# A change to a kernel

A Trainium2 kernel in Tile. Each change is traced through the code before it is run; then its result is given, and at the end why.

## The inputs

From the reference program:

~~~python
D_MODEL = 1024
BATCH = 1
SEQ = 1024
DEPTH = 2
N_META = 16
ATT_HEAD_DIM = 64
ATT_HEADS = D_MODEL // ATT_HEAD_DIM
ATT_KV_HEADS = ATT_HEADS // 8
ATT_WIDTH = ATT_HEADS * ATT_HEAD_DIM
ATT_KV_WIDTH = ATT_KV_HEADS * ATT_HEAD_DIM
WINDOW = 128
ATT_BLOCK = 128
ROT_DIM = ATT_HEAD_DIM // 4
ROPE_THETA = 500000.0
M_HEADS = 4
M_V_DIM = D_MODEL // M_HEADS
M_QK_DIM = M_V_DIM // 2
M_WIDTH = M_HEADS * M_V_DIM
M_QK_WIDTH = M_HEADS * M_QK_DIM
CHUNK = 64
CONV_K = 4
MIX_WIDTH = ATT_WIDTH + M_WIDTH
SPLIT_SIZES = (ATT_WIDTH, ATT_KV_WIDTH, ATT_KV_WIDTH, ATT_WIDTH,
               M_QK_WIDTH, M_QK_WIDTH, M_WIDTH, M_HEADS, M_HEADS, M_WIDTH, M_WIDTH)
IN_WIDTH = sum(SPLIT_SIZES)
EPS = 1e-6
NEG = -1e30
kernel_name = "hymba_swa_sink_mlstm_hybrid"
_drawn_inputs = setup_inputs
def setup_inputs(seed: int = 0) -> dict:
    key = jax.random.key(seed)
    ks = jax.random.split(key, 13)
    f32 = jnp.float32
    n = lambda k, shape, s: jax.random.normal(k, shape, f32) * s
    return {
        "x": n(ks[0], (BATCH, SEQ, D_MODEL), 1.0),
        "meta": n(ks[1], (N_META, D_MODEL), 1.0),
        "norm_g": 1.0 + n(ks[2], (DEPTH, D_MODEL), 0.02),
        "w_in": n(ks[3], (DEPTH, D_MODEL, IN_WIDTH), D_MODEL ** -0.5),
        "attn_q_norm_g": 1.0 + n(ks[4], (DEPTH, ATT_HEAD_DIM), 0.02),
        "attn_k_norm_g": 1.0 + n(ks[5], (DEPTH, ATT_HEAD_DIM), 0.02),
        "attn_sink": n(ks[6], (DEPTH, ATT_HEADS), 0.5),
        "mlstm_conv_w": n(ks[7], (DEPTH, CONV_K, 2 * M_QK_WIDTH), CONV_K ** -0.5),
        "mlstm_conv_b": n(ks[8], (DEPTH, 2 * M_QK_WIDTH), 0.02),
        "mlstm_b_i": n(ks[9], (DEPTH, M_HEADS), 0.1),
        "mlstm_b_f": jnp.linspace(3.0, 6.0, M_HEADS, dtype=f32)[None, :] + n(ks[10], (DEPTH, M_HEADS), 0.1),
        "mlstm_out_norm_g": 1.0 + n(ks[11], (DEPTH, M_WIDTH), 0.02),
        "w_out": n(ks[12], (DEPTH, MIX_WIDTH, D_MODEL), 0.5 * MIX_WIDTH ** -0.5),
    }
def setup_inputs(seed=0):
    import zlib
    import numpy as np
    out = dict(_drawn_inputs(seed))
    spreads = {}
    factors = {'norm_g': 8.0,
     'attn_q_norm_g': 8.0,
     'attn_k_norm_g': 8.0,
     'attn_sink': 8.0,
     'mlstm_conv_b': 48.505,
     'mlstm_b_i': 64.0,
     'mlstm_out_norm_g': 8.0}
    for name, (base, spread) in spreads.items():
        noise = np.random.default_rng([zlib.crc32(name.encode()), seed]).standard_normal(out[name].shape)
        drawn = base * np.exp(spread * noise) if base else spread * noise
        out[name] = __import__('jax').numpy.asarray(drawn.astype(out[name].dtype))
    for name, factor in factors.items():
        out[name] = (out[name] * factor).astype(out[name].dtype)
    return out
~~~

## The kernel

This version passes the check below. Parts that the changes do not touch are left out, as marked.

~~~python
import math
from contextlib import ExitStack
import numpy as np
import concourse.bacc as bacc
import concourse.bass as bass
import concourse.tile as tile
from concourse import mybir
from concourse.bass_utils import run_bass_kernel_spmd
F32 = mybir.dt.float32
F32R = mybir.dt.float32r
U32 = mybir.dt.uint32
AF = mybir.ActivationFunctionType
ALU = mybir.AluOpType
N_META, SEQ, D = 16, 1024, 1024
L = N_META + SEQ
DEPTH = 2
HEADS, KV, DH = 16, 2, 64
MH, MQK, MV = 4, 128, 256
EPS = 1e-6
# ... lines 20 to 22 left out
C_AQ, C_AK, C_AG, C_MQ, C_MK, C_MV, C_MI, C_MO, C_MG = (
    0, 1024, 1280, 2304, 2816, 3328, 4352, 4360, 5384)
TT = [(0, 16)] + [(16 + 128 * i, 128) for i in range(8)]
CH = [(0, 272, range(0, 3)), (272, 384, range(3, 6)), (656, 384, range(6, 9))]
NR = 36
UW = 1152
NPAIR = 8
def _tables():
# ... lines 31 to 35 left out
    for t, (t0, n) in enumerate(TT):
# ... lines 37 to 42 left out
    cst[:, 128:164] = -0.5
    for r in range(64):
        cst[r, 164 + r // 16 % 2] = 1.0
    return {
        "kcs": kcs.reshape(128, 144),
        "mask": np.concatenate([k <= q, k > q], axis=1).astype(f),
        "cst": cst,
        "tri": np.where(q <= k, 0.0, NEG).astype(f),
# ... lines 51 to 60 stand in the diff
    sm = ctx.enter_context(tc.tile_pool(name="small", bufs=1))
    up = ctx.enter_context(tc.tile_pool(name="units", bufs=16))
    tp_ = ctx.enter_context(tc.tile_pool(name="t384", bufs=5))
    ptp = ctx.enter_context(tc.tile_pool(name="p512", bufs=4))
    wkp = ctx.enter_context(tc.tile_pool(name="work", bufs=5))
    rawp = ctx.enter_context(tc.tile_pool(name="raw", bufs=2))
    dr = ctx.enter_context(tc.tile_pool(name="scratch", bufs=1, space=bass.MemoryType.DRAM))
    pj = ctx.enter_context(tc.tile_pool(name="pj", bufs=2, space=PS))
# ... lines 69 to 71 left out
    def banks(*pools):
        stage[0].close()
        stage[0] = ExitStack()
        for name, n in pools:
            bp[name] = stage[0].enter_context(
                tc.tile_pool(name=name, bufs=n, space=PS, reuse_waits="tile"))
# ... lines 78 to 81 left out
    H = big.tile([128, 16, L], F32R, name="H")
# ... lines 83 to 87 left out
    spool = dr.tile([16, 128, L], F32, name="spool")
    class Rot:
        def __init__(self, views):
            self.v, self.i = views, 0
# ... lines 92 to 95 left out
    def unit(dt=F32):
        return up.tile([128, UW], dt, name="u")
    def t384(n=384):
        return tp_.tile([128, 384], F32, name="t")[:, :n]
    def p512(dt, n=512):
        return ptp.tile([128, 516], dt, name="p512")[:, :n]
    def w1k(dt=F32):
        return wkp.tile([128, 272], dt, name="w1k")
    cst = cp.tile([128, 166], F32, name="cst")
    sy.dma_start(cst, I["cst"])
    ident = cst[:, 0:128]
    nhalf = cst[:, 128:164]
# ... lines 108 to 115 left out
    def wpair(segs, kt, raw=None):
        eng = gp if raw is None else ve
        if raw is None:
            raw = rawp.tile([128, 2, 264], F32, name="raw")
        pair = RING[:, ring_i[0] % NPAIR]
        ring_i[0] += 1
        o = 0
        for src, c0, n in segs:
            sy.dma_start(raw[:, :, o:o + n],
# ... lines 125 to 132 stand in the diff
        ps = [wpair([(w, c, n) for c, n in segs], 2 * i, raws[i]) for i in range(4)]
        return [(ps[k // 2][:, 0, k % 2], ps[k // 2][:, 1, k % 2]) for k in range(8)]
    def wout(l, k, c0, i):
        raw = rawp.tile([128, 2, 264], F32, name="raw").rearrange("p a b -> p (a b)")[:, 0:512]
        pair = RING[:, ring_i[0] % NPAIR]
        ring_i[0] += 1
        sy.dma_start(raw, I["w_out"][l][k * 128:(k + 1) * 128, c0:c0 + 512])
        hi, lo = [pair[:, a].rearrange("p a b -> p (a b)")[:, 0:512] for a in range(2)]
        sc.activation(hi, raw, AF.Copy)
        (ve if i % 3 == 2 else gp).tensor_tensor(lo, raw, hi, op=ALU.subtract)
        return hi, lo
    def mm3(out, pairs):
        n = len(pairs) * 3
        i = 0
        for (ah, al), (bh, bl) in pairs:
            for a, b in ((ah, bh), (ah, bl), (al, bh)):
                pin(pe.matmul(out, a, b, start=(i == 0), stop=(i == n - 1)))
                i += 1
    def fold(ps, n):
        a = w1k()
        sc.activation(a[:16, :n], ps[32:48, :n], AF.Copy)
        ve.tensor_tensor(a[:16, :n], ps[:16, :n], a[:16, :n], op=ALU.add)
        return a
    def projT(wg, co, t0, n):
        ps = bank("pj")
        mm3(ps[:, :n], [((wh[:, co:co + 128], wl[:, co:co + 128]),
                         (H[:, k, t0:t0 + n], H[:, 8 + k, t0:t0 + n]))
                        for k, (wh, wl) in enumerate(wg)])
        return ps
    def projN(wg, t, ncol):
        t0, p = TT[t]
        ps = bank("pj")
        if t == 0:
            for i, ws in enumerate(wg):
                for k, w in enumerate(ws):
                    pin(pe.matmul(ps[:48, :ncol], HM[:, i, :], w[:, 0:ncol],
                              start=(i + k == 0), stop=(i == 7 and k == 1)))
            return fold(ps, ncol)
        mm3(ps[:p, :ncol], [((H[:, k, t0:t0 + p], H[:, 8 + k, t0:t0 + p]),
                             (wh[:, 0:ncol], wl[:, 0:ncol]))
                            for k, (wh, wl) in enumerate(wg)])
        return ps
    def mm3_parts(out, pairs, parts):
        n = len(pairs)
        def part(a, e):
            for k in range(a, e):
                (ah, al), (bh, bl) = pairs[k]()
                for i, (x, y) in enumerate(((ah, bh), (ah, bl), (al, bh))):
                    pin(pe.matmul(out(), x, y, start=(k + i == 0), stop=(k == n - 1 and i == 2)))
        return [lambda a=n * i // parts, e=n * (i + 1) // parts: part(a, e) for i in range(parts)]
    def chain(tasks, f):
        last = tasks[-1]
        return tasks[:-1] + [lambda: (last(), f())]
    def projT_parts(wgf, co, t0, n, done):
        box = []
        def out():
            if not box:
                box.append(bank("pj"))
# ... lines 191 to 196 left out
    def projN_parts(wgf, ts, ncol, done):
# ... lines 198 to 201 left out
        def dst(i, p):
            if not box:
                box.append(bank("pj"))
            return box[0][:p, ncol * i:ncol * i + ncol]
        def pair(k, t0, p):
            wh, wl = wgf()[k]
            return (H[:, k, t0:t0 + p], H[:, 8 + k, t0:t0 + p]), (wh[:, 0:ncol], wl[:, 0:ncol])
        for i, t in enumerate(ts):
            t0, p = TT[t]
            out += mm3_parts(lambda i=i, p=p: dst(i, p), [lambda k=k, t0=t0, p=p: pair(k, t0, p) for k in range(8)], 3)
        return chain(out, lambda: done(box[0]))
    def weave(fg, bg):
# ... lines 214 to 222 stand in the diff
        v = sm.tile([128, 2], F32, name="nv", bufs=2)
        ve.tensor_reduce(v[:p, 0:1], ssq_ap, axis=mybir.AxisListType.X, op=ALU.add)
        ve.tensor_scalar(v[:p, 0:1], v[:p, 0:1], 1.0 / D, EPS, ALU.mult, ALU.add)
        gp.tensor_tensor(v[:p, 1:2], v[:p, 0:1], nhalf[:p, 0:1], op=ALU.pow)
        for g in range(2):
            if gbc is None:
                ve.tensor_scalar(xh[g][:p, :], xh[g][:p, :], v[:p, 1:2], None, ALU.mult)
            for i in range(2 if gbc is not None else 0):
                xs = xh[g][:p, 256 * i:256 * i + 256]
                ve.scalar_tensor_tensor(xs, xs, v[:p, 1:2], gbc[2 * g + i][:p, 0:256], ALU.mult, ALU.mult)
            ps = bank("pt")
            for k in range(4):
                pin(pe.transpose(ps[:, k * p:(k + 1) * p], xh[g][:p, k * 128:(k + 1) * 128], ident[:p, :p]))
            src = ps[:, 0:4 * p].rearrange("p (k t) -> p k t", k=4)
            hi = H[:, 4 * g:4 * g + 4, t0:t0 + p]
            sc.activation(hi, src, AF.Copy)
            ve.tensor_tensor(H[:, 8 + 4 * g:12 + 4 * g, t0:t0 + p], src, hi, op=ALU.subtract)
# ... lines 240 to 243 left out
    def load_g(l):
        out = []
        for i in range(4):
            g = w1k()
            sy.dma_start(g[:, 0:256], I["norm_g"][l, 256 * i:256 * i + 256].partition_broadcast(128))
            out.append(g)
        return out
    def load_tile(t):
        t0, p = TT[t]
        xt = unit()
        sy.dma_start(xt[:p, 0:D], I["meta"] if t == 0 else I["x"][t0 - 16:t0 + 112, :])
        return xt
    def first_norm(t, xt, G):
        t0, p = TT[t]
        st = sm.tile([128, 2], F32, name="nst", bufs=2)
        xg = []
        for i in range(2):
            j = bank("pss") if i else bank("po")
            sc.activation(j[:p, :], xt[:p, 512 * i:512 * i + 512], AF.Square, accum_out=st[:p, i:i + 1])
            y = p512(F32)
# ... lines 264 to 268 left out
    gb = cp.tile([128, 2, 8], F32, name="gb")
# ... lines 270 to 292 left out
    for l in range(DEPTH):
        last = l == DEPTH - 1
        first_q = 1 if last else 0
        Ks = [unit(F32R) for _ in range(2)]
        AV = unit(F32R)[:, 0:896].rearrange("p (t c) -> p t c", t=7)
        DV = unit(F32R)[:, 0:896].rearrange("p (t c) -> p t c", t=7)
        VM = sm.tile([128, 2, 2, 128], F32R, name="VM")
        KR = unit()[:, :].rearrange("p (t c) -> p t c", t=9)
        VR = unit()[:, :].rearrange("p (t c) -> p t c", t=9)
        KT = unit()[:, :].rearrange("p (a c) -> p a c", a=8)
        SS = []
        blk = [0, 0]
        def k_chain(kg, ta, tb):
            nt = tb - ta
            X = unit()
# ... lines 308 to 312 left out
            sq, rk = ssk[:, 0, 0:2 * nt], ssk[:, 1, 0:2 * nt]
            ve.tensor_reduce(sq, KQ.rearrange("p (a c) -> p a c", c=64), axis=mybir.AxisListType.X, op=ALU.add)
            ve.tensor_scalar(sq, sq, 1.0 / DH, EPS, ALU.mult, ALU.add)
            gp.tensor_tensor(rk, sq, nhalf[:, 0:2 * nt], op=ALU.pow)
            k4 = kr.rearrange("p t (v c) -> p t v c", v=2)
            shp = [128, nt, 2, 64]
            ve.tensor_tensor(k4, k4, rk.rearrange("p (t v c) -> p t v c", t=nt, c=1).to_broadcast(shp), op=ALU.mult)
            ve.tensor_tensor(k4, k4, kg[:, 0:64].rearrange("p (a b c) -> p a b c", a=1, b=1).to_broadcast(shp),
                             op=ALU.mult)
            rope(ve, k4, X[:, 640:1152], [kcs[:, 0, ta:tb], kcs[:, 1, ta:tb]] * 2, nt, 2)
            k5 = k4[:, :, :, 16:64]
            ve.tensor_tensor(k5, k5, kg[:, 80:128].rearrange("p (a b c) -> p a b c", a=1, b=1)
                             .to_broadcast([128, nt, 2, 48]), op=ALU.mult)
        def rope(eng, x4, tmp, cs, nt, nh):
            n = nt * nh * 8
            p = x4.shape[0]
            tm = [tmp[:p, n * i:n * i + n].rearrange("p (t v c) -> p t v c", t=nt, v=nh) for i in range(2)]
            cb = [c.rearrange("p t (v c) -> p t v c", v=1).to_broadcast([p, nt, nh, 8]) for c in cs]
            x1, x2 = x4[:, :, :, 0:8], x4[:, :, :, 8:16]
            eng.tensor_tensor(tm[0], x2, cb[1], op=ALU.mult)
            eng.tensor_tensor(tm[1], x1, cb[3], op=ALU.mult)
            eng.tensor_tensor(x1, x1, cb[0], op=ALU.mult)
            eng.tensor_tensor(x2, x2, cb[2], op=ALU.mult)
            eng.tensor_tensor(x1, x1, tm[0], op=ALU.subtract)
            eng.tensor_tensor(x2, x2, tm[1], op=ALU.add)
        def k_turn(g):
            if g == 0:
                ps = bank("po")
                pin(pe.transpose(ps[:, 0:16], KR[:16, 0, :], ident[:16, :16]))
                sc.activation(KT[:, :, 0:16], ps[:, 0:16].rearrange("p (a c) -> p a c", a=1)
                              .to_broadcast([128, 8, 16]), AF.Copy)
            ps = bank("pt")
            for i in range(4):
                pin(pe.transpose(ps[:, 128 * i:128 * i + 128], KR[:, 4 * g + 1 + i, :], ident))
            sc.activation(KT[:, 4 * g:4 * g + 4, 16:144], ps[:, 0:512].rearrange("p (a c) -> p a c", a=4), AF.Copy)
        def k_stacks(kv, g, i):
            s0 = 64 * kv
            src = KT[s0:s0 + 64, 4 * g:4 * g + 4].rearrange("p a c -> p (a c)")
# ... lines 351 to 357 stand in the diff
                sc.activation(T[:, :, 0:64], src, AF.Copy)
                eng.tensor_tensor(T[:, :, 64:128], src, T[:, :, 0:64], op=ALU.subtract)
            a, e = (1, 5) if g == 0 else (5, 8)
            put(AV[:, a - 1:e - 1], VR[:, a:e, w], gp)
            a, e = (2, 5) if g == 0 else (5, 9)
            d = w1k()[:, 0:64 * (e - a)].rearrange("p (t c) -> p t c", c=64)
            gp.tensor_tensor(d, VR[:, a:e, w], VR[:, a - 1:e - 1, w], op=ALU.subtract)
            put(DV[:, a - 2:e - 2], d, gp)
        def v_meta():
            x = w1k()[0:64, 0:128]
            for i in range(4):
                sy.dma_start(x[16 * i:16 * i + 16], VR[:16, 0])
            vs = x.rearrange("p (v c) -> p v c", v=2)
            for h in range(2):
                hi, lo = [VM[0:64, :, h, c:c + 64] for c in (0, 64)]
                sc.activation(hi, vs, AF.Copy, scale=hrow[0:64, h:h + 1])
                ve.scalar_tensor_tensor(lo, vs, hrow[0:64, h:h + 1], hi, ALU.mult, ALU.subtract)
        def kv_tasks():
            if l == 0:
                xt = {0: load_tile(0)}
                G = unit()
                sy.dma_start(G[:, 0:D], I["norm_g"][0].partition_broadcast(128))
                xt[1], xt[2] = load_tile(1), load_tile(2)
            if l == 0:
                ws = [unit() for _ in range(2)]
                wg = wgroup(l, [(C_AK, 256)],
                            [ws[i // 2][:, 528 * (i % 2):528 * (i % 2) + 528].rearrange("p (a b) -> p a b", a=2)
                             for i in range(4)])
            else:
                wg = wgroup(l, [(C_AK, 256)])
            if l == 0:
# ... lines 389 to 391 left out
                sy.dma_start(mask, I["mask"])
                sy.dma_start(kcs.rearrange("p a b c -> p (a b c)"), I["kcs"])
                parameters()
                for t in range(2):
                    first_norm(t, xt[t], G)
            kg = w1k()
            sy.dma_start(kg[:, 0:64], I["attn_k_norm_g"][l].partition_broadcast(128))
# ... lines 399 to 406 left out
            for t, (t0, p) in enumerate(TT):
# ... lines 408 to 411 left out
                sc.activation(VR[:p, t, :], ps[:p, 128:256], AF.Copy, scale=0.5)
# ... lines 413 to 419 left out
        def q_tasks(m, wgf, st):
            def scale(eng, x4, r):
                p, nt = x4.shape[0], x4.shape[1]
                eng.tensor_tensor(x4, x4, r.rearrange("p t (v c) -> p t v c", c=1).to_broadcast([p, nt, 4, 64]),
                                  op=ALU.mult)
            def turn(eng, x4, a, T, part):
                p, nt = x4.shape[0], x4.shape[1]
                T = T[:p, 0:64 * nt].rearrange("p (t v c) -> p t v c", t=nt, v=4)
                tb = qrt[:p, a:a + nt].rearrange("p t (v c) -> p t v c", v=1).to_broadcast([p, nt, 4, 32])
                if part == 0:
                    for i in range(2):
                        eng.tensor_tensor(T[:, :, :, 8 * i:8 * i + 8], x4[:, :, :, 8 - 8 * i:16 - 8 * i],
                                          tb[:, :, :, 16 + 8 * i:24 + 8 * i], op=ALU.mult)
                else:
                    x = x4[:, :, :, 0:16]
                    eng.tensor_tensor(x, x, tb[:, :, :, 0:16], op=ALU.mult)
                    eng.tensor_tensor(x, x, T, op=ALU.add)
            def finish(ts, ps):
                t, n = ts[-1], 256 * len(ts)
                p = TT[t][1]
                if ts[0] in (first_q, 1, 5):
                    st["X", t > 4] = unit()
                    if "ss" not in st or t > 4:
                        st["T"] = t384()
                        st["ss"] = sm.tile([128, 2, 5, 4], F32, name="ssq_", bufs=2)
                    if t == 0:
                        st["XM"] = w1k()[:16, 0:256]
                ss = st["ss"]
                i = (ts[0] - 1) % 4 if t else 4
                x = st["XM"] if t == 0 else st["X", t > 4][:, 256 * i:256 * i + n]
                sq = t384(256)[:p] if t == 0 else ps[:p, 0:n]
                sc.activation(x, ps[:p, 0:n], AF.Copy)
# ... lines 452 to 466 stand in the diff
                st["post", t > 4] = ([lambda i=i: scale(ve, x4[:, 2 * i:2 * i + 2], ss[:, 1, 2 * i:2 * i + 2])
                                                for i in range(2)] +
                                     [lambda i=i: turn(ve, x4, t - 3, T, i) for i in range(2)])
            tl = ([[0]] if first_q == 0 else []) + [[1, 2], [3, 4], [5, 6], [7, 8]]
            return [x for ts in tl for x in projN_parts(wgf, ts, 256, lambda ps, ts=ts: finish(ts, ps))]
        def q_post(st, half):
            return [lambda i=i: st["post", half][i]() for i in range(4)]
        def q_put(Q, ps, n):
# ... lines 475 to 482 stand in the diff
            return A[j]["Q", g]
        def q_stacks(j, g, tag="pj"):
            c0 = 128 * (j % 2)
            U = q_unit(j, g)
            ps = bank(tag)
            X = A[j]["q"]["X", g == 1]
            for i in range(4):
                pin(pe.transpose(ps[:, 128 * i:128 * i + 128], X[:, 256 * i + c0:256 * i + c0 + 128], ident))
            q_put(U[:, 0:1024], ps, 512)
        def q_meta_turn(j, ps):
            c0 = 128 * (j % 2)
            pin(pe.transpose(ps, A[j]["q"]["XM"][:, c0:c0 + 128], ident[:16, :16]))
        def q_meta(j, ps):
            q_meta_turn(j, ps)
            q_put(q_unit(j, 0)[:, 1024:1056], ps, 16)
        def g_tasks(j, wgf, co, st):
            def chunk_parts(c):
                a, n, _ = CH[c]
                e = a + n
                a = N_META if (c == 0 and last) else a
                def finish(ps):
                    if c == 0:
# ... lines 505 to 511 stand in the diff
            gp.tensor_tensor(y[:, a:e], y[:, a:e], g, op=ALU.mult)
            if k < 14:
                sy.dma_start(spool[k, :, a:e], y[:, a:e])
        def cols(S, o, step, n):
            return bass.AP(tensor=S.tensor, offset=o, ap=[[1024, 128], [step, 2], [1, n]])
        def att_tasks(j, st):
            kv = j // 4
            live = {}
            def s1(b):
                t0, p = TT[b]
                S = SS[blk[0] % 2]
                blk[0] += 1
                k0, kn, o = (0, 16, 128) if b == 0 else (0, 144, 128) if b == 1 else (16 + (b - 2) * 144, 272, 0)
                for h in range(2):
                    U = st["Q", b > 4]
                    i = (b - 1) % 4
                    lq = U[:, 1024 + 16 * h:1040 + 16 * h] if b == 0 else U[:, 512 * h + 128 * i:512 * h + 128 * i + 128]
                    for i in range(2):
                        pin(pe.matmul(S[:p, h, o + 2 - 2 * h:o + 2 - 2 * h + kn], lq, Ks[i][:, k0:k0 + kn],
                                  start=(i == 0), stop=(i == 1)))
                if st.setdefault("S", 0) < 2:
                    ve.tensor_copy(cols(S, 1, 783, 1), snk[:, l, 2 * j:2 * j + 2].rearrange("p (h c) -> p h c", c=1))
                st["S"] += 1
                band = cols(S, 2, 654, 128)
                if b == 0:
                    ve.memset(band[:p], NEG)
                    mk = mask[:p, 128:144].bitcast(U32).rearrange("p (a c) -> p a c", a=1).to_broadcast([p, 2, 16])
                    ve.copy_predicated(cols(S, 130, 510, 16)[:p], mk,
                                       neg[:p].rearrange("p (a c) -> p a c", a=1).to_broadcast([p, 2, 16]))
                else:
                    if b == 1:
                        ve.memset(cols(S, 2, 510, 128), NEG)
                    ve.copy_predicated(band, mask.bitcast(U32).rearrange("p (h c) -> p h c", h=2),
                                       cols(S, 146, 366, 128))
                mx = sm.tile([128, 3, 2], F32, name="mx", bufs=4)
# ... lines 547 to 565 stand in the diff
                pin(pe.transpose(tm, P[:p, 129:161], ident[:p, :p]))
                if b > 0:
                    for h in range(2):
                        pin(pe.transpose(X[:, 128 * h:128 * h + 128], P[:, 1 + 160 * h:129 + 160 * h], ident))
                metas = b == 5 and j < 7 and first_q == 0
                if metas:
                    q_meta_turn(j + 1, X[:, 384:400])
# ... lines 573 to 587 stand in the diff
                if b > 0:
                    for i in range(2):
                        pin(pe.matmul(O, AV[:, max(b - 2, 0)], HL[:, 256 * i:256 * i + 256], start=(i == 0), stop=False))
                live[b] = pm, OW, O
            def s4(b):
                t0, p = TT[b]
                pm, OW, O = live.pop(b)
                G = st["G"]
                prods = [(VM[:, kv, h, :], pm[:, 0:p], O[:, p * h:p * h + p]) for h in range(2)]
                if b > 1:
                    prods += [(DV[:, b - 2], OW[:, c:c + 256], O) for c in (0, 256)]
                for i, (V, R, o) in enumerate(prods):
# ... lines 600 to 614 stand in the diff
        AC = sm.tile([128, NR], F32, name="AC")
        LNS = -0.5 * math.log(MQK)
        def gates(GR):
            zf = GT[:, 1].rearrange("p t h -> p (t h)")
            li = GT[:, 0].rearrange("p t h -> p (t h)")
            e = sm.tile([128, NR], F32, name="ge")
            lf = sm.tile([128, NR], F32, name="glf")
            sc.activation(e, zf, AF.Abs)
            sc.activation(e, e, AF.Exp, scale=-1.0)
            sc.activation(e, e, AF.Ln, bias=1.0)
            ve.scalar_tensor_tensor(lf, zf, 0.0, e, ALU.min, ALU.subtract)
            ps = bank("po")
            pin(pe.transpose(ps[:NR, 0:128], li, ident))
            pin(pe.transpose(ps[:NR, 128:256], lf, ident))
            LF, B, U, CU, T4, nMt = [GR[:NR, 128 * i:128 * i + 128] for i in range(6)]
            ve.tensor_copy(LF, ps[:NR, 128:256])
            ve.tensor_tensor_scan(B, LF, LF, 0.0, ALU.add, ALU.bypass)
            ve.tensor_tensor(U, ps[:NR, 0:128], B, op=ALU.subtract)
            ve.tensor_tensor_scan(CU, U, U, -3e38, ALU.max, ALU.max)
            p1 = bank("po")
            pin(pe.transpose(p1[0:1, 0:NR], CU[:, 127:128], ident[:NR, :NR]))
            pin(pe.transpose(p1[0:1, 64:64 + NR], B[:, 127:128], ident[:NR, :NR]))
# ... lines 637 to 640 left out
            for h in range(4):
                ve.tensor_tensor_scan(rw[:, 2, 1:9, h], rw[:, 0, 0:8, h], rw[:, 1, 0:8, h], 0.0,
                                      ALU.max, ALU.add)
            p2 = bank("po")
            pin(pe.matmul(p2[:NR, 0:1], rw[:, 2].rearrange("p t h -> p (t h)"), ident[0:1, 0:1],
# ... lines 646 to 648 left out
            ve.tensor_scalar(nMt, CU, cols[:, 0:1], -1.0, ALU.max, ALU.mult)
            ve.tensor_scalar(cols[:, 1:2], nMt[:, 127:128], LNS, None, ALU.add)
            ve.tensor_tensor(T4, nMt, B, op=ALU.subtract)
            sy.dma_start(em[l], nMt)
            sc.activation(LF, nMt, AF.Exp, bias=cols[:, 0:1])
            sc.activation(T4, T4, AF.Exp)
            sc.activation(CU, U, AF.Exp, bias=cols[:, 1:2])
            ve.tensor_scalar(U, U, LNS, None, ALU.add)
            sc.activation(cols[:, 2:3], nMt[:, 127:128], AF.Exp, bias=cols[:, 0:1])
            p3 = bank("po")
            for i, src in enumerate((LF, T4, CU, U)):
                pin(pe.transpose(p3[:, 64 * i:64 * i + NR], src, ident[:NR, :NR]))
            ve.tensor_copy(TK, p3[:, 0:256].rearrange("p (a r) -> p a r", a=4)[:, :, 0:NR])
            p4 = bank("po")
            pin(pe.matmul(p4[:, 0:NR], cols[:, 2:3].to_broadcast([NR, 128]), ident[:NR, :NR],
                      start=True, stop=True))
            ve.tensor_copy(AC, p4[:, 0:NR])
        def v_units(st):
# ... lines 667 to 669 left out
            Vu = [unit()[:, 0:1032].rearrange("p (t c) -> p t c", t=4) for _ in range(2)]
            st["V"] = lambda t: Vm if t == 0 else Vu[(t - 1) // 4][:, (t - 1) % 4]
            for T in [Vm[:, :]] + [u[:, t, :] for u in Vu for t in range(4)]:
                ve.memset(T[:, 256:257], 1.0)
                ve.memset(T[:, 257:258], 0.0)
        def v_tasks(h, wgf, st):
            def tile_task(t):
# ... lines 677 to 680 left out
                sc.activation(st["V"](t)[:p, 0:256], ps[:p, 0:256], AF.Copy)
            return [lambda t=t: tile_task(t) for t in range(9)]
        def v_parts(h, wgf, st):
            def finish(t, ps):
                p = TT[t][1]
                if t == 0:
                    v_units(st)
# ... lines 688 to 695 stand in the diff
                tj = which * 4 + h
                wcol = lambda i: cw[:, l, 8 * i + tj:8 * i + tj + 1]
                if c == 0:
                    st["qk"[which]] = unit()[:, :L]
                    st["raw"] = unit()
                    gp.memset(st["raw"][:, 0:3], 0.0)
                out, RAW = st["qk"[which]], st["raw"]
                t0, n, _ = CH[c]
                ps = projT(wgf(), 128 * which, t0, n)
                sc.activation(RAW[:, 3 + t0:3 + t0 + n], ps[:, :n], AF.Copy)
                z = t384(n)
                ve.tensor_scalar(z, RAW[:, t0:t0 + n], wcol(0), cw[:, l, 32 + tj:33 + tj],
                                 ALU.mult, ALU.add)
                for i in range(1, 4):
                    ve.scalar_tensor_tensor(z, RAW[:, t0 + i:t0 + i + n], wcol(i), z, ALU.mult, ALU.add)
                th = t384(n)
                sc.activation(th, z, AF.Tanh)
                ve.scalar_tensor_tensor(out[:, t0:t0 + n], th, 1.0, z, ALU.add, ALU.mult)
            return [lambda w=w, c=c: chunk_task(w, c) for w in range(2) for c in range(3)]
        def mo_tasks(u, wgf, st, held=None):
            def chunk_task(c):
                a, n, _ = CH[c]
                e = a + n
                a = N_META if (c == 0 and last) else a
# ... lines 720 to 722 left out
                sc.activation(t1, ps[:, :n], AF.Tanh, scale=0.5)
                ps = projT(wgf(), 128, a, n)
                t2 = t384(n)
                sc.activation(t2, ps[:, :n], AF.Tanh, scale=0.5)
                ve.scalar_tensor_tensor(t2, t2, 1.0, ps[:, :n], ALU.add, ALU.mult)
                if held is None:
                    ve.scalar_tensor_tensor(t1, t1, 1.0, t2, ALU.add, ALU.mult)
                    gate_store(8 + u, st["Y"][u % 2], t1, a, e)
                    return
                if c == 0:
                    st["G", u] = unit()
                t3 = st["G", u][:, a:e]
                ve.scalar_tensor_tensor(t3, t1, 1.0, t2, ALU.add, ALU.mult)
                held.append(lambda: gate_store(8 + u, st["Y"][u % 2], t3, a, e))
            return [lambda c=c: chunk_task(c) for c in range(3)]
        def m_tasks(h, st):
            live = {}
# ... lines 740 to 749 left out
            def sa(c):
# ... lines 751 to 821 left out
            def sc_(c):
# ... lines 823 to 825 left out
                hs = live.pop(c)
                ph = bank("pt")
                for f in range(2):
                    pin(pe.transpose(ph[:, 128 * f:128 * f + p], hs[:p, 128 * f:128 * f + 128], ident[:p, :p]))
                for f in range(2):
                    u = 2 * h + f
                    sc.activation(st["Y"][f][:, t0:t0 + p], ph[:, 128 * f:128 * f + p], AF.Copy,
                                  scale=cw[:, l, 40 + u:41 + u])
            out = [begin]
            for c in range(11):
                if c < 9:
                    out.append(lambda c=c: sa(c))
                if 0 <= c - 1 < 9:
                    out.append(lambda c=c - 1: sb(c))
                if 0 <= c - 2 < 9:
                    out.append(lambda c=c - 2: sc_(c))
            return out
        A = [{} for _ in range(8)]
        M = [{} for _ in range(4)]
        def group(segs):
            ps = []
            def more():
                if len(ps) < 4:
                    ps.append(wpair([(I["w_in"][l], c, n) for c, n in segs], 2 * len(ps)))
            def get():
                while len(ps) < 4:
                    more()
                return [(ps[k // 2][:, 0, k % 2], ps[k // 2][:, 1, k % 2]) for k in range(8)]
            get.more = more
            return get
        QQ = [{} for _ in range(4)]
        for j in range(8):
            A[j]["q"] = QQ[j // 2]
        wq = [group([(C_AQ + 256 * m, 256)]) for m in range(4)]
        wg = [group([(C_AG + 256 * m, 256)]) for m in range(4)]
        wv = [group([(C_MV + 256 * h, 256)] + ([(C_MI, 8)] if h == 0 else [])) for h in range(4)]
# ... lines 862 to 867 stand in the diff
        at = {n0 + 6: [lambda: k_turn(0), lambda: (k_stacks(0, 0, 0), k_stacks(0, 0, 1)), lambda: v_stacks(0, 0)],
# ... lines 869 to 878 stand in the diff
        steps = [(j, *x) for j in range(8) for x in att_tasks(j, A[j])]
# ... lines 880 to 893 stand in the diff
                if (j2, b2) == (3, 5):
                    out.append(lambda: v_stacks(1, 0))
                if (j2, b2) == (3, 8):
                    out.append(lambda: v_stacks(1, 1))
            return out
        for j in range(8):
            if j % 2 == 0:
                fg = g_tasks(j, wg[j // 2], 0, A[j]) + g_tasks(j + 1, wg[j // 2], 128, A[j + 1])
                nxt = wq[j // 2 + 1] if j < 6 else wv[0]
            elif j < 7:
                fg = q_tasks(j // 2 + 1, wq[j // 2 + 1], QQ[j // 2 + 1])
                nxt = wg[j // 2 + 1]
            else:
                v_units(M[0])
                M[0]["GR"] = unit()
# ... lines 909 to 916 stand in the diff
                at.setdefault(10, []).append(lambda: q_stacks(7, 1))
            else:
                at.setdefault((9 if j else 8) + extra, []).append(lambda j=j: q_stacks(j, 1))
                at.setdefault(21 + extra if j % 2 else 20, []).append(lambda j=j: q_stacks(j + 1, 0))
            if j in (1, 3, 5):
                for i, x in enumerate(q_post(QQ[j // 2 + 1], False)):
                    at.setdefault(13 + i + extra, []).append(x)
            for i, x in enumerate(late):
                at.setdefault(1 + i, []).append(x)
            late = q_post(QQ[j // 2 + 1], True) if j in (1, 3, 5) else []
            fg = [lambda x=x, extra=at.get(i, ()): [f() for f in (*extra, x)] for i, x in enumerate(fg)]
# ... lines 928 to 933 stand in the diff
        for f in cv[2:]:
            f()
        CX, CR = unit(), unit(F32R)
        Cb = [CX[:, 288 * i:288 * i + 258] for i in range(3)]
        Cr = [(CR[:, 516 * i:516 * i + 258], CR[:, 516 * i + 258:516 * i + 516]) for i in range(2)]
        weave(v_tasks(1, wv[1], M[1]) + conv_tasks(1, wc[1], M[1]), m_tasks(0, M[0]))
        for h in (1, 2):
# ... lines 941 to 951 left out
        s0 = N_META if last else 0
        ylo = {}
        for i, k in enumerate(order):
            ylo[k] = unit(F32R)
            for c, (t0, n, _) in enumerate(CH):
                a = s0 if c == 0 else t0
                if k < 14:
                    y = p512(F32, t0 + n - a) if (i + c) % 2 else t384(t0 + n - a)
                    sy.dma_start(y, spool[k, :, a:t0 + n])
                else:
                    y = ym[k - 14][:, a:t0 + n]
                hi = H[:, k, a:t0 + n]
                sc.activation(hi, y, AF.Copy)
                if a == 0:
                    sc.activation(ylo[k][:, L:L + 32], y[:, 0:32], AF.Copy)
                    gp.tensor_tensor(ylo[k][:, L + 32:L + 48], y[:, 0:16], ylo[k][:, L:L + 16], op=ALU.subtract)
                eng = gp if i % 3 == 2 else ve
                eng.tensor_tensor(ylo[k][:, a:t0 + n], y, hi, op=ALU.subtract)
        if not last:
# ... lines 971 to 974 left out
        for grp in (range(first_q, 5), range(5, 9)):
            for hf in range(2):
                c0 = 512 * hf
# ... lines 978 to 981 left out
                def product(i, k, t, w):
# ... lines 983 to 989 left out
                    else:
                        hi, lo = H[:, k, t0:t0 + p], ylo[k][:, t0:t0 + p]
# ... lines 992 to 1000 left out
                for t in grp:
# ... lines 1002 to 1005 left out
                    if l > 0:
                        src = x1[t0:t0 + p, c0:c0 + 512]
                    elif t == 0:
                        src = I["meta"][:, c0:c0 + 512]
                    else:
                        src = I["x"][t0 - 16:t0 + 112, c0:c0 + 512]
# ... lines 1012 to 1026 left out
def kernel(**inputs):
# ... lines 1028 to 1031 left out
    I = {k: nc.dram_tensor(f"in_{k}_dram", v.shape, mybir.dt.from_np(v.dtype), kind="ExternalInput").ap()
         for k, v in arrs.items()}
    O = {"out": nc.dram_tensor("out_0_dram", (SEQ, D), F32, kind="ExternalOutput").ap()}
# ... lines 1035 to 1040 left out
~~~

## The check

Each version is built for the chip and then run in the instruction-level simulator with its race detector on. The run must end, and the outputs must be finite and agree with the reference within bounds. A version can fail by a data race, a semaphore race, a deadlock, NaN or inf, wrong values, a read of memory that it has not written, or a refusal by the build. The simulator fills memory that was never written with NaN and refuses most reads of bytes that still belong to an earlier tile. Tile gives a tile its slot at its first write; tiles of one tag take their slots in the order in which the code first writes them, while other ready work may be reordered; a deadlock over slots is found when the kernel is built.

## Change 1, to the kernel above

~~~diff
--- before.py
+++ after.py
@@ -51,10 +51,33 @@
     }
 def build(ctx, tc, I, O):
     nc = tc.nc
-    ve, sc, gp, pe, sy = nc.vector, nc.scalar, nc.gpsimd, nc.tensor, nc.sync
+    pe, sy = nc.tensor, nc.sync
     in_order = [False]
     def pin(ins):
         return tc.keep_in_program_order(ins) if in_order[0] else ins
+    class Pinned:
+        def __init__(self, engine):
+            self.engine = engine
+        def __getattr__(self, name):
+            f = getattr(self.engine, name)
+            return lambda *a, **k: pin(f(*a, **k))
+    ve, sc, gp = Pinned(nc.vector), Pinned(nc.scalar), Pinned(nc.gpsimd)
+    pend = []
+    def after(n, f):
+        if in_order[0]:
+            pend.append([n, f])
+        else:
+            f()
+    def tick():
+        for x in pend:
+            x[0] -= 1
+        due = [x for x in pend if x[0] <= 0]
+        pend[:] = [x for x in pend if x[0] > 0]
+        for _, f in due:
+            f()
+    def flush():
+        while pend:
+            tick()
     PS = bass.MemoryType.PSUM
     cp = ctx.enter_context(tc.tile_pool(name="const", bufs=1))
     big = ctx.enter_context(tc.tile_pool(name="big", bufs=1))
@@ -125,8 +148,10 @@
                          src[kt * 128:(kt + 2) * 128, c0:c0 + n].rearrange("(k p) c -> p k c", p=128))
             o += n
         hi, lo = pair[:, 0, :, 0:o], pair[:, 1, :, 0:o]
-        sc.activation(hi, raw[:, :, 0:o], AF.Copy)
-        eng.tensor_tensor(lo, raw[:, :, 0:o], hi, op=ALU.subtract)
+        def split():
+            sc.activation(hi, raw[:, :, 0:o], AF.Copy)
+            after(1, lambda: eng.tensor_tensor(lo, raw[:, :, 0:o], hi, op=ALU.subtract))
+        after(7, split)
         return pair
     def wgroup(l, segs, raws=(None,) * 4):
         w = I["w_in"][l]
@@ -214,9 +239,11 @@
         done = 0
         for i, f in enumerate(fg):
             f()
+            tick()
             upto = (i + 1) * len(bg) // len(fg)
             for g in bg[done:upto]:
                 g()
+                tick()
             done = upto
     def norm_tile(t, xh, ssq_ap, gbc):
         t0, p = TT[t]
@@ -351,7 +378,7 @@
             d = 64 - s0 if i else s0
             hi, lo = [T[d:d + 64, 576 * g:576 * g + 576] for T in Ks]
             sc.activation(hi, src, AF.Copy)
-            ve.tensor_tensor(lo, src, Ks[0][s0:s0 + 64, 576 * g:576 * g + 576], op=ALU.subtract)
+            after(1, lambda: ve.tensor_tensor(lo, src, Ks[0][s0:s0 + 64, 576 * g:576 * g + 576], op=ALU.subtract))
         def v_stacks(kv, g):
             w = slice(64 * kv, 64 * kv + 64)
             def put(T, src, eng):
@@ -452,15 +479,19 @@
                 sc.activation(sq, ps[:p, 0:n], AF.Square)
                 e = i + len(ts)
                 sa, ra = ss[:p, 0, i:e], ss[:p, 1, i:e]
-                ve.tensor_reduce(sa, sq.rearrange("p (a c) -> p a c", c=64), axis=mybir.AxisListType.X, op=ALU.add)
-                ve.tensor_scalar(sa, sa, 64.0 * EPS, None, ALU.add)
-                gp.tensor_tensor(ra, sa, nhalf[:p, 0:4 * (e - i)].rearrange("p (t v) -> p t v", v=4), op=ALU.pow)
                 T = st["T"]
-                if t == 0:
-                    xm = x.rearrange("p (t v c) -> p t v c", t=1, v=4)
-                    scale(gp, xm, ra)
-                    for i in range(2):
-                        turn(gp, xm, 0, T[:, 256:320], i)
+                def norm():
+                    ve.tensor_reduce(sa, sq.rearrange("p (a c) -> p a c", c=64), axis=mybir.AxisListType.X, op=ALU.add)
+                    ve.tensor_scalar(sa, sa, 64.0 * EPS, None, ALU.add)
+                    after(1, power)
+                def power():
+                    gp.tensor_tensor(ra, sa, nhalf[:p, 0:4 * (e - i)].rearrange("p (t v) -> p t v", v=4), op=ALU.pow)
+                    if t == 0:
+                        xm = x.rearrange("p (t v c) -> p t v c", t=1, v=4)
+                        scale(gp, xm, ra)
+                        for i_ in range(2):
+                            turn(gp, xm, 0, T[:, 256:320], i_)
+                after(2, norm)
                 if t not in (4, 8):
                     return
                 x4 = st["X", t > 4][:, 0:1024].rearrange("p (t v c) -> p t v c", t=4, v=4)
@@ -475,8 +506,10 @@
             Q = Q.rearrange("p (h c) -> p h c", h=2)
             sc.activation(Q[0:64, 0], ps[0:64, 0:n], AF.Copy)
             sc.activation(Q[64:128, 1], ps[64:128, 0:n], AF.Copy)
-            ve.tensor_tensor(Q[64:128, 0], ps[0:64, 0:n], Q[0:64, 0], op=ALU.subtract)
-            ve.tensor_tensor(Q[0:64, 1], ps[64:128, 0:n], Q[64:128, 1], op=ALU.subtract)
+            def low():
+                ve.tensor_tensor(Q[64:128, 0], ps[0:64, 0:n], Q[0:64, 0], op=ALU.subtract)
+                ve.tensor_tensor(Q[0:64, 1], ps[64:128, 0:n], Q[64:128, 1], op=ALU.subtract)
+            after(1, low)
         def q_unit(j, g):
             if ("Q", g) not in A[j]:
                 A[j]["Q", g] = unit(F32R)
@@ -505,7 +538,8 @@
                         st["G"] = unit()
                     th = t384(e - a)
                     sc.activation(th, ps[:, :e - a], AF.Tanh, scale=0.5)
-                    ve.scalar_tensor_tensor(st["G"][:, a:e], th, 1.0, ps[:, :e - a], ALU.add, ALU.mult)
+                    g = st["G"][:, a:e]
+                    after(1, lambda: ve.scalar_tensor_tensor(g, th, 1.0, ps[:, :e - a], ALU.add, ALU.mult))
                 return projT_parts(wgf, co, a, e - a, finish)
             return [x for c in range(3) for x in chunk_parts(c)]
         def gate_store(k, y, g, a, e):
@@ -547,19 +581,23 @@
                 P = tp_.tile([128, 384], F32, name="t")
                 ve.tensor_reduce(mx[:p, 0], cols(S, 1, 639, 145)[:p], axis=mybir.AxisListType.X, op=ALU.max,
                                  negate=True)
-                for h in range(2):
-                    sc.activation(P[:p, 145 * h:145 * h + 145], S[:p, h, 1 + 127 * h:146 + 127 * h], AF.Exp,
-                                  bias=mx[:p, 0, h:h + 1], accum_out=mx[:p, 1, h:h + 1])
-                ve.reciprocal(mx[:p, 2], mx[:p, 1])
-                for h in range(2):
-                    Pn = P[:p, 1 + 144 * h:145 + 144 * h]
-                    sc.activation(Pn, Pn, AF.Copy, scale=mx[:p, 2, h:h + 1])
+                def exp():
+                    for h in range(2):
+                        sc.activation(P[:p, 145 * h:145 * h + 145], S[:p, h, 1 + 127 * h:146 + 127 * h], AF.Exp,
+                                      bias=mx[:p, 0, h:h + 1], accum_out=mx[:p, 1, h:h + 1])
+                    after(2, normalise)
+                def normalise():
+                    ve.reciprocal(mx[:p, 2], mx[:p, 1])
+                    for h in range(2):
+                        Pn = P[:p, 1 + 144 * h:145 + 144 * h]
+                        sc.activation(Pn, Pn, AF.Copy, scale=mx[:p, 2, h:h + 1])
+                after(1, exp)
                 live[b] = P
             def s2(b):
                 p = TT[b][1]
                 P = live.pop(b)
                 X = bank("T")
-                HL = OW = None
+                HL = None
                 pm = ptm[blk[1] % 2]
                 blk[1] += 1
                 tm = X[0:32, 256:256 + p]
@@ -573,15 +611,19 @@
                 if b > 0:
                     HL = p512(F32R)
                     sc.activation(HL[:, 0:256], X[:, 0:256], AF.Copy)
-                    ve.tensor_tensor(HL[:, 256:512], X[:, 0:256], HL[:, 0:256], op=ALU.subtract)
                 sc.activation(pm[0:32, 0:p], tm, AF.Copy)
-                ve.tensor_tensor(pm[32:64, 0:p], tm, pm[0:32, 0:p], op=ALU.subtract)
-                if b > 1:
-                    OW = p512(F32R)
-                    gp.affine_select(OW, HL, [[0, 4], [1, 128]], ALU.is_ge, 0.0, base=0, channel_multiplier=-1)
-                live[b] = pm, HL, OW
-                if metas:
-                    q_put(q_unit(j + 1, 0)[:, 1024:1056], X[:, 384:400], 16)
+                def low():
+                    OW = None
+                    if b > 0:
+                        ve.tensor_tensor(HL[:, 256:512], X[:, 0:256], HL[:, 0:256], op=ALU.subtract)
+                    ve.tensor_tensor(pm[32:64, 0:p], tm, pm[0:32, 0:p], op=ALU.subtract)
+                    if b > 1:
+                        OW = p512(F32R)
+                        gp.affine_select(OW, HL, [[0, 4], [1, 128]], ALU.is_ge, 0.0, base=0, channel_multiplier=-1)
+                    live[b] = pm, HL, OW
+                    if metas:
+                        q_put(q_unit(j + 1, 0)[:, 1024:1056], X[:, 384:400], 16)
+                after(1, low)
             def s3(b):
                 pm, HL, OW = live.pop(b)
                 O = bank("O")[:, 0:256]
@@ -600,15 +642,17 @@
                     pin(pe.matmul(o, V, R, start=(b == 0), stop=(b == 0 or i == len(prods) - 1)))
                 up = w1k()
                 sc.activation(up[0:64, 0:2 * p], O[64:128, 0:2 * p], AF.Copy)
-                y = w1k()
-                for h in range(2):
-                    ve.tensor_tensor(y[64 * h:64 * h + 64, :p], O[0:64, p * h:p * h + p],
-                                     up[0:64, p * h:p * h + p], op=ALU.add)
-                gp.tensor_tensor(G[:, t0:t0 + p], G[:, t0:t0 + p], y[:, 0:p], op=ALU.mult)
-                for t0, n, tiles in CH:
-                    if b == tiles[-1]:
-                        a = N_META if (t0 == 0 and last) else t0
-                        sy.dma_start(spool[j, :, a:t0 + n], G[:, a:t0 + n])
+                def gate():
+                    y = w1k()
+                    for h in range(2):
+                        ve.tensor_tensor(y[64 * h:64 * h + 64, :p], O[0:64, p * h:p * h + p],
+                                         up[0:64, p * h:p * h + p], op=ALU.add)
+                    gp.tensor_tensor(G[:, t0:t0 + p], G[:, t0:t0 + p], y[:, 0:p], op=ALU.mult)
+                    for c0, n, tiles in CH:
+                        if b == tiles[-1]:
+                            a = N_META if (c0 == 0 and last) else c0
+                            sy.dma_start(spool[j, :, a:c0 + n], G[:, a:c0 + n])
+                after(1, gate)
             return [(b, s1, s2, s3, s4) for b in range(first_q, 9)]
         GT = sm.tile([128, 2, 9, 4], F32, name="GT")
         TK = sm.tile([128, 4, NR], F32, name="TK")
@@ -688,8 +732,8 @@
                     ve.memset(GT[:, 0], NEG)
                     ve.memset(GT[:, 1], 100.0)
                 sc.activation(st["V"](t)[:p, 0:256], ps[:p, 0:256], AF.Copy)
-                ve.tensor_tensor(GT[:p, :, t, :], ps[:p, 256:264].rearrange("p (g h) -> p g h", g=2),
-                                 gb[:p, l, :].rearrange("p (g h) -> p g h", g=2), op=ALU.add)
+                after(1, lambda: ve.tensor_tensor(GT[:p, :, t, :], ps[:p, 256:264].rearrange("p (g h) -> p g h", g=2),
+                                                  gb[:p, l, :].rearrange("p (g h) -> p g h", g=2), op=ALU.add))
             return [x for t in range(9) for x in projN_parts(wgf, [t], 264, lambda ps, t=t: finish(t, ps))]
         def conv_tasks(h, wgf, st):
             def chunk_task(which, c):
@@ -862,6 +906,7 @@
         wc = [group([(C_MQ + 128 * h, 128), (C_MK + 128 * h, 128)]) for h in range(4)]
         wo = [group([(C_MO + 128 * u, 128), (C_MG + 128 * u, 128)]) for u in range(8)]
         kv_tasks()
+        wq[0]()
         in_order[0] = True
         fq = q_tasks(0, wq[0], QQ[0])
         n0 = len(fq) - 24
@@ -869,10 +914,13 @@
               n0 + 15: [lambda: k_turn(1), lambda: (k_stacks(0, 1, 0), k_stacks(0, 1, 1)), lambda: v_stacks(0, 1)],
               n0 + 21: [lambda: q_stacks(0, 0, "pss")] + ([lambda: q_meta(0, bank("po")[:, 0:16])] if first_q == 0 else [])}
         at[n0 + 12] = q_post(QQ[0], False)
+        for i in (2, 7, 12, 17):
+            at.setdefault(n0 + i, []).append(wg[0].more)
         for i, f in enumerate(fq):
             for g in at.get(i, ()):
                 g()
             f()
+            tick()
         late = q_post(QQ[0], True)
         banks(("S", 1), ("T", 1), ("O", 1))
         SS[:] = [bp["S"].tile([128, 2, 512], F32, name=f"S{i}") for i in range(2)]
@@ -880,14 +928,14 @@
         ns = len(steps) // 8
         def step(i):
             out = []
+            if 0 <= i - 2 < len(steps):
+                b1, s2 = steps[i - 2][1], steps[i - 2][3]
+                out.append(lambda: s2(b1))
             if i < len(steps):
                 j, b, s1 = steps[i][:3]
                 out.append(lambda: s1(b))
                 if (j, b) in ((3, 6), (3, 7), (4, 1), (4, 2)):
                     out.append(lambda: k_stacks(1, j - 3, b - 6 if j == 3 else b - 1))
-            if 0 <= i - 2 < len(steps):
-                b1, s2 = steps[i - 2][1], steps[i - 2][3]
-                out.append(lambda: s2(b1))
             if 0 <= i - 3 < len(steps):
                 j2, b2, _, _, s3, s4 = steps[i - 3]
                 out += [lambda: s3(b2), lambda: s4(b2)]
@@ -909,8 +957,6 @@
                 ve.memset(M[0]["GR"][:, 0:1], 0.0)
                 fg = v_parts(0, wv[0], M[0])
                 nxt = wc[0]
-            if j == 0:
-                wg[0]()
             extra = len(fg) - 24 if j in (1, 3, 5) else 0
             at = {i: [nxt.more] for i in (3, 8, 12, 17)}
             if j == 7:
@@ -928,6 +974,7 @@
             weave(fg, [x for i in range(j * ns, j * ns + ns) for x in step(i)])
         cv = conv_tasks(0, wc[0], M[0])
         weave(cv[:2], step(8 * ns) + step(8 * ns + 1) + step(8 * ns + 2))
+        flush()
         in_order[0] = False
         banks(*WORK)
         gates(M[0]["GR"])
~~~

### Trace

1. Hunks in order.
- `Pinned` wraps vector, scalar and gpsimd so their instructions are pinned while `in_order[0]`. `after`, `tick` and `flush` add a list `pend` of delayed emissions.
- `wpair`: the hi/lo split of a weight pair is delayed 7 ticks and the lo subtract one more. It touches the `raw` tag (2 bufs) and `RING`.
- `weave`: a tick after each fg and bg task.
- `k_stacks`: the lo subtract into `Ks` is delayed 1.
- `q_tasks.finish`: reduce and add delayed 2, pow delayed 1 more; touches `ss`, `XM`, `T`.
- `q_put`: the two subtracts delayed 1.
- `g_tasks`: gate multiply delayed 1.
- `s1`, `s2`, `s4`: exp, normalise, low and gate delayed; tags `t`, `p512`, `w1k`, banks S, T, O.
- `v_parts`: `GT` add delayed 1.
- Driver: `wq[0]()` before `in_order`; `wg[0].more` at n0+2, 7, 12, 17; ticks in the fq loop; `s2` moved before `s1` in `step`; `flush()` before `in_order[0] = False`.

2. Machinery. `tick` decrements every entry, takes those at 0 out, then runs them. An `after` called inside a due function appends a fresh entry that is not decremented until the next tick, so no entry is lost. `flush` loops until `pend` is empty. With `in_order` False, `after` calls `f()` at once, so `kv_tasks` and `wq[0]()` emit as before. `Pinned.__getattr__` returns a caller that passes its result to `pin`; the kernel uses these names only as method callers.

3. Weight splits: does a split come after its reader? In the fq loop there is one tick per iteration. `projN_parts` gives 3 parts per tile, so `[[1,2],[3,4],[5,6],[7,8]]` gives 24 tasks; with tile 0, a single task, there are 25, and n0 = 1 for l = 0, n0 = 0 for l = 1. A `more` at n0+2 sees its 7th tick at the end of n0+8. The one at n0+17 sees ticks n0+17 to n0+23, so its hi is emitted at the end of the last iteration, and its lo at the first tick of the j = 0 weave. That pair holds k = 6 and 7. There are at most four parts per chunk, and fg[0] reads only k = 0, 1. In time.
The `raw` tag: tiles are written at n0+2 and n0+7; the third at n0+12 needs the first released, whose split ended by the n0+9 tick. No slot cycle there. In later weaves the ticks are denser, so 7 ticks pass within a few fg tasks, before the next `more`.

4. `k_stacks` delayed subtract: `hi`, `lo`, `src` and `s0` are locals of each call, so the lambda binds that call's values. Calls at n0+6 and n0+15 finish by the tick of the same iteration; `s1` first reads `Ks` in the j = 0 weave. It closes on `after(1, ...)` falling due before that weave.

5. `finish` of `q_tasks`: is `ss[:, 1]` written before `scale` reads it? The fq loop is `for g in at.get(i, ()): g()`, then `f()`, then `tick()`. Run it for l = 0, n0 = 1.
- `[0]`: task 0, finish inside it. Norm is emitted at the end of task 1, power at the end of task 2.
- `[1,2]`: tasks 1 to 6, finish in task 6 (n0+5). `after(2, norm)`: count 1 after task 6, norm at the end of 7, power at the end of 8. This writes `ss[:, 1, 0:2]`.
- `[3,4]`: tasks 7 to 12, finish in task 12 (n0+11). `chain` puts `done` in the last task. `t` is 4, so `st["post", False]` is set there at once. The norm count falls to 1 at the end of task 12.
- Iteration 13 = n0+12: `at[n0 + 12] = q_post(QQ[0], False)` holds four lambdas plus `wg[0].more`, and all run before `f()` and `tick()`.
The second lambda is `scale(ve, x4[:, 2:4], ss[:, 1, 2:4])`. The bytes `ss[:, 1, 2:4]` are `ra` of `[3,4]`: i = (3 - 1) % 4 = 2, e = 4. Their only writer is `power`, `gp.tensor_tensor(ra, sa, ...)`. Norm comes at the end of iteration 13, power at the end of 14. So the read is emitted before its write.

6. Can something else order or fill those bytes? Tile derives dependencies from the emission order, so the later pow is a write after the read, not its producer. Pinning also keeps the vector read where it was emitted. `ss` is `sm.tile([128, 2, 5, 4], ..., name="ssq_", bufs=2)`, created for m = 0 in the first finish of l = 0; it is not reset. Writers before iteration 13 are the tile 0 column (index 4, 16 partitions) and columns 0 to 1. `sa` of `[3,4]` is not written by then either. No printed line writes row 1, columns 2 to 3, and this is the first use of that tag. The multiply thus takes unwritten bytes, NaN in the simulator, into `X` for tiles 3 and 4, on every schedule.
The `finish` body shows no branch that would skip the delay: `in_order[0] = True` stands before `fq`.

7. The same path elsewhere. `late = q_post(QQ[0], True)` runs from fg 1 of the j = 0 weave on, one per index; norm fires on the tick after fg[0], and the bg tasks add a tick each, so power is out before the second `scale` at fg 2. For j = 1, 3, 5 the posts stand at 13+i+extra, while finish falls at extra+11 and bg ticks lie between: the tick after 11, bg ticks and fg 12 cover the three needed. Only the fq loop, with one tick per iteration and all four posts at n0+12, is short.

8. Attention delays. After `s1` the next tick emits exp, two ticks later normalise; `s2` for the block comes two steps later, and a step has about four tasks, so P is ready. `s2` pops `live[b]`, and `low` sets it at the next tick; `s3` for that block comes a step later. `low` assigns its own OW, and `HL`, `pm`, `tm` and `X` belong to the call. In `gate`, the loop variable is renamed `c0`, so `t0` stays the tile's start. `flush()` ends the last gates before `gates()`. The `GT` add binds `t` through `finish` parameters. These places close.

9. `q_put` at n0+21: `low` reads `ps` one tick later in the same iteration, before another `bank("pss")` request is printed. It does not matter after step 5.

10. Forecast. The fault met first is the read in `scale` of `ss[:, 1, 2:4]` at n0+12 of layer 0, two ticks before its writer is emitted. It is certain, not schedule dependent. It should show as a read of never-written memory; the alternative label is NaN on the way, since those bytes are NaN-filled.

Verdict before the run: it reads memory that it has not written, or goes out of bounds (chance of passing: 4 in 100).

### Result

The version read memory that it had not written, or went out of bounds.

~~~text
RuntimeError: Attempt to read data for sbuf tensor ssq__774 (id: 93) accessed memory that's uninitialized
~~~

## Trying a fix

Step 5 found it, and step 6 rules out another writer: `ssq__774` is the `ssq_` tile `ss`, whose row 1, columns 2 to 3 the second `scale` reads at n0+12, while `power` follows at the end of n0+13. The posts must start at n0+14 or later; `q_stacks` needs them before n0+21.

~~~diff
--- before.py
+++ after.py
@@ -914,5 +914,5 @@
               n0 + 15: [lambda: k_turn(1), lambda: (k_stacks(0, 1, 0), k_stacks(0, 1, 1)), lambda: v_stacks(0, 1)],
               n0 + 21: [lambda: q_stacks(0, 0, "pss")] + ([lambda: q_meta(0, bank("po")[:, 0:16])] if first_q == 0 else [])}
-        at[n0 + 12] = q_post(QQ[0], False)
+        at[n0 + 14] = q_post(QQ[0], False)
         for i in (2, 7, 12, 17):
             at.setdefault(n0 + i, []).append(wg[0].more)
~~~

At n0+14 both `power` writes of the first half have been emitted, so each `scale` has its producer. The key n0+14 is free, the fetch at n0+12 keeps its own list through `setdefault`, the old `T` is finished before n0+17 asks for a new one, and `q_stacks` at n0+21 still reads turned `X`. The later posts have enough ticks. The remaining risk is a second fault in the delayed attention work that this read hid. Chance of passing: 82 in 100.

The patched version passed the check.

The pass confirms that moving the four posts to n0+14 cures the read; the patched version was not run on a chip. All of the change's delays stay. The posts give up two iterations of lead before `q_stacks` at n0+21. The cause's "must start at n0+14 or later" is too wide: the first `scale` reads columns 0 to 1, filled before n0+12, and only the second needs n0+14. The code shows no other place to mend.

## Why change 1 failed

The rule comes from the code: a read has to be emitted after the write that fills its bytes. Before the change the reduce, add and pow stood directly in `finish`, so slot n0+12 came after them.

A chip would be harmed too (not run): the pow is later in program order, so queries of tiles 3 and 4 would be scaled by whatever SBUF held.

The trace in hindsight. The forecast made before the first run was right. Step 5 decided it, with step 6 showing that no earlier writer fills columns 2 to 3.

Step 3 rested on left-out lines of `projT_parts`: "four parts per chunk" and "fg[0] reads only k = 0, 1" are guesses there. Step 2's remark on names used only as method callers also covers unprinted lines.

The result settles step 10's doubt between an unwritten read and NaN. The failing run stopped there, so it says nothing of the later delays; the patched version keeps the delays of steps 3, 4, 8 and 9 and passes.

To carry over. When a computation is deferred by a count of ticks, recount every fixed-index consumer of its output: add up the chained delays from the task that starts them and check that the reader's slot lies after the last one, separately for each loop, since the number of ticks per iteration differs.
